# A change to a kernel

A Trainium2 kernel in Tile. Each change is traced through the code before it is run; then its result is given, and at the end why.

## The inputs

From the reference program:

~~~python
D_MODEL = 1024
BATCH = 1
SEQ = 256
DEPTH = 1
N_MEM = 256
HEAD_DIM = 64
FOX_HEADS = D_MODEL // HEAD_DIM
FOX_W = FOX_HEADS * HEAD_DIM
SB_HEADS = D_MODEL // HEAD_DIM
SB_W = SB_HEADS * HEAD_DIM
LRU_W = D_MODEL
LRU_BLOCKS = D_MODEL // HEAD_DIM
LRU_BW = LRU_W // LRU_BLOCKS
LRU_CONV = 4
LRU_C = 8.0
MEM_HEADS = 4
MEM_HD = D_MODEL // MEM_HEADS
MEM_W = MEM_HEADS * MEM_HD
N_BRANCH = 4
BRANCH_W = D_MODEL
D_FF = ((8 * D_MODEL // 3 + 255) // 256) * 256
FFN_CONV = 3
Q_BLOCK = 128
EPS = 1e-6
N_IN = 3 * FOX_W + FOX_HEADS + 2 * LRU_W + 3 * SB_W + MEM_W + N_BRANCH * D_MODEL
DEPTH_2 = 2
GRID_W = 64
CTX_LEN = 256
N_HEADS = 8
N_KV_HEADS = 2
HEAD_DIM_2 = 128
Q_PER_KV = N_HEADS // N_KV_HEADS
ROPE_THETA = 10000.0
GLA_HEADS = 4
GLA_DK = D_MODEL // 2 // GLA_HEADS
GLA_DV = D_MODEL // GLA_HEADS
GLA_RANK = 16
GLA_TAU = 16.0
GLA_CHUNK = 64
CONV_CH = D_MODEL
CONV_WIDTH = 31
D_FF_2 = -(-8 * D_MODEL // (3 * 256)) * 256
ALPHA = (2.0 * DEPTH_2) ** 0.25
def setup_inputs(seed=0):
    out = dict(first_inputs(seed))
    for name, value in second_inputs(seed + 1).items():
        if name != "x":
            out[name + "_2"] = value
    return out
def setup_inputs(seed=0):
    import zlib
    import numpy as np
    out = dict(_drawn_inputs(seed))
    spreads = {}
    factors = {'attn_norm_g': 6.676,
     'mem_norm_g': 8.0,
     'fox_q_norm_g': 8.0,
     'fox_k_norm_g': 8.0,
     'lru_conv_b': 5.65,
     'lru_b_a': 8.0,
     'lru_b_x': 8.0,
     'mem_q_norm_g': 8.0,
     'mem_k_norm_g': 8.0,
     'b_gate': 8.0,
     'ffn_norm_g': 4.93,
     'ffn_conv_b': 8.0,
     'ctx_2': 8.0,
     'c_ctx_2': 8.0,
     'b_ada_2': 6.706,
     'q_norm_2': 8.0,
     'k_norm_2': 8.0,
     'w_att_o_2': 7.4,
     'gla_w_a2_2': 8.0,
     'gla_b_a_2': 8.0,
     'gla_norm_2': 8.0,
     'conv_b_dw_2': 8.0,
     'conv_ln_g_2': 8.0,
     'conv_ln_b_2': 8.0}
    for name, (base, spread) in spreads.items():
        noise = np.random.default_rng([zlib.crc32(name.encode()), seed]).standard_normal(out[name].shape)
        drawn = base * np.exp(spread * noise) if base else spread * noise
        out[name] = jnp.asarray(drawn.astype(out[name].dtype))
    for name, factor in factors.items():
        out[name] = (out[name] * factor).astype(out[name].dtype)
    return out
~~~

## The kernel

This version passes the check below. Parts that the changes do not touch are left out, as marked.

~~~python
import math
from contextlib import ExitStack, contextmanager
import numpy as np
import concourse.bass as bass
import concourse.tile as tile
from concourse import mybir
F32 = mybir.dt.float32
F32R = mybir.dt.float32r
I32 = mybir.dt.int32
U8 = mybir.dt.uint8
AF = mybir.ActivationFunctionType
ALU = mybir.AluOpType
AX = mybir.AxisListType
P = 128
D = 1024
T = 256
KT = 8
FT = 22
EPS = 1e-6
ALPHA = 4.0 ** 0.25
# ... lines 21 to 33 left out
HALVES = ((6, 5), (6, 5))
WHOLE = ((8, 8, 6),)
# ... lines 36 to 48 left out
    for name, _, n in p:
# ... lines 50 to 71 left out
def _consts():
# ... lines 73 to 93 left out
    co, si = np.cos(ang).T, np.sin(ang).T
# ... lines 95 to 99 left out
        same = (i[:, None] // (2 * s)) == (i[None] // (2 * s))
# ... lines 101 to 103 left out
def _pack(x):
    ws = np.zeros((NUNITS, P, 1024), np.float32)
    def f(m):
        return m.reshape(KT, P, m.shape[1] // P, P).transpose(2, 1, 0, 3)
# ... lines 108 to 145 left out
    for l in range(2):
# ... lines 147 to 161 left out
        glu = col("glu")
# ... lines 163 to 213 left out
    w2 = np.zeros((2, 33, 2, 512), np.float32)
# ... lines 215 to 217 left out
        w2[l, 32] = x["gla_b_a_2"][l]
    def fm(a):
        return a.reshape(T, KT, P).transpose(2, 1, 0)
    tok = np.stack([fm(x["x"][0]), fm(x["mem"][0]), fm(x["ctx_2"][0])])
# ... lines 222 to 224 left out
class Builder:
    def __init__(self, tc, a, ctx):
        self.tc, self.nc, self.a, self.ctx = tc, tc.nc, a, ctx
        self.n_lo = 0
        ep = lambda **k: ctx.enter_context(tc.tile_pool(**k))
        self.cp = ep(name="cp", bufs=1)
        self.wp = ep(name="wp", bufs=3)
        self.mmp = ep(name="mmp", bufs=4, space=bass.MemoryType.PSUM)
        self.atp = ep(name="atp", bufs=3, space=bass.MemoryType.PSUM)
        self.stp = ep(name="stp", bufs=1, space=bass.MemoryType.PSUM)
    def act(self, out, in_, f=AF.Copy, **k):
        return self.nc.scalar.activation(out, in_, f, **k)
    def tt(self, out, a, b, op, eng=None):
        return (eng or self.nc.vector).tensor_tensor(out=out, in0=a, in1=b, op=op)
    def stt(self, out, a, s, b, op0, op1):
        return self.nc.vector.scalar_tensor_tensor(out=out, in0=a, scalar=s, in1=b, op0=op0, op1=op1)
    def ts(self, out, a, s1, s2, op0, op1=None, eng=None):
        kw = {} if op1 is None else {"op1": op1}
        return (eng or self.nc.vector).tensor_scalar(out=out, in0=a, scalar1=s1, scalar2=s2, op0=op0, **kw)
    def mm(self, out, l, r, start=True, stop=True, **k):
        return self.nc.tensor.matmul(out, lhsT=l, rhs=r, start=start, stop=stop, **k)
# ... lines 246 to 248 left out
    def pvc(self, n, i=0):
        o = PV[n][0] + i
        return self.pv[:, o:o + 1]
    def pvs(self, n):
        return self.pv[:, slice(*PV[n])]
    def cst(self, n):
        return self.cc[:, slice(*CC[n])]
    @contextmanager
    def pool(self, name, side=None):
        kw = {} if side is None else {"side": side}
        with self.tc.tile_pool(name=name, bufs=1, reuse_waits="tile", **kw) as p:
            yield p
    @contextmanager
    def phase(self, name, t1=6, t2=6, t4=0):
        old = getattr(self, "tmp", None)
        with self.pool(name) as p:
            self.tmp = (p, {"t1": t1, "t2": t2, "t4": t4})
            yield p
        self.tmp = old
    def t(self, name, w=T, rows=P):
        p, bufs = self.tmp
        tag = "t1" if w <= T else "t2" if w <= 512 else "t4"
        return p.tile([rows, w], F32, tag=tag, name=name, bufs=bufs[tag])
# ... lines 272 to 274 left out
        return self.atp.tile([P, 512], F32, tag="at", name=name)
    def st(self):
        return self.stp.tile([P, 512], F32, tag="st", name="st")
    def split(self, src, hi, lo, eng=None):
        self.act(hi, src)
        self.tt(lo, src, hi.bitcast(F32), ALU.subtract, eng or self.lo_eng())
    def psplit(self, ps, hi, lo):
        self.act(hi, ps)
        self.tt(lo, ps, hi.bitcast(F32), ALU.subtract)
    def unit(self, idx, n=1024):
        raw = self.wp.tile([P, 1024], F32, tag="raw", name="raw", bufs=3)
        self.nc.sync.dma_start(raw[:, :n], self.a["ws"][idx, :, :n])
        hi = self.wp.tile([P, 1024], F32R, tag="whi", name="whi", bufs=3)
# ... lines 288 to 290 left out
    def mm3(self, o, w, x, nk, xk, first=True, last=True):
# ... lines 292 to 300 left out
    def proj(self, name, n, h, N, evac, u0=0):
        g = 512 // N
        hh, hl = h
        for i in range(0, n, g):
            ps = self.mmp.tile([P, 512], F32, tag="mm", name="mm")
            m = min(g, n - i)
            for j in range(m):
                w = self.unit(POS[name] + u0 + i + j)
                self.mm3(ps[:, j * N:(j + 1) * N], w, (lambda k: hh[:, k], lambda k: hl[:, k]), KT, 0)
            evac(ps[:, :m * N], i)
    def proj_pair(self, name, ft, ha, hb, N):
        out = []
        ps = None
        for j, (hh, hl) in enumerate((ha, hb)):
            if N == 512 or j == 0:
                ps = self.mmp.tile([P, 512], F32, tag="mm", name="mm")
            o = ps[:, :N] if N == 512 else ps[:, j * N:(j + 1) * N]
            w = self.unit(POS[name] + 2 * ft + j)
            self.mm3(o, w, (lambda k, hh=hh: hh[:, k], lambda k, hl=hl: hl[:, k]), KT, 0)
            out.append(o)
        return out
    def proj_tok(self, name, cols, h, N, evac):
        hh, hl = h
        for c in range(cols // T):
            w = [self.unit(POS[name] + 2 * c + j) for j in range(2)]
            for t0 in range(0, N // P, 2):
                ps = self.mmp.tile([P, 512], F32, tag="mm", name="mm")
                for t in range(2):
                    o = ps[:, t * T:(t + 1) * T]
                    tok = slice((t0 + t) * P, (t0 + t + 1) * P)
                    n = 0
                    for x, part in ((hh, 0), (hl, 0), (hh, 1)):
                        for k in range(KT):
                            wk = w[k // 4][part][:, (k % 4) * T:(k % 4 + 1) * T]
                            self.mm(o, x[:, k, tok], wk, start=n == 0, stop=n == 23)
                            n += 1
                evac(ps, t0, c * T)
    def rsqrt(self, ps, w):
        v, r, t = self.t("nv", w), self.t("nr", w), self.t("nt", w)
        self.ts(v, ps, EPS, None, ALU.add)
        self.ts(r.bitcast(I32), v.bitcast(I32), -0.5, float(0x5F377000), ALU.mult, ALU.add)
        for c in (1.5009, 1.5000006):
            self.tt(t, r, r, ALU.mult)
            self.stt(t, t, -0.5, v, ALU.mult, ALU.mult)
            self.stt(r, t, c, r, ALU.add, ALU.mult)
        return r
    def mean(self, x):
        s = self.t("fsum")
        self.nc.vector.tensor_reduce(out=s, in_=x.rearrange("p f n -> p n f"), axis=AX.X, op=ALU.add)
# ... lines 350 to 382 stand in the diff
        prs = []
        for qt in range(2):
            ps = self.ps("lg")
            o = 0
            for seg in segs:
                n = seg[0].shape[-1]
                for c, (qc, kc) in enumerate(zip(q, seg)):
                    self.mm(ps[:, o:o + n], qc[:, qt * P:(qt + 1) * P], kc, start=c == 0, stop=c == len(q) - 1)
                o += n
            nm, sm, rs = self.col("nm"), self.col("sm"), self.col("rs")
            self.nc.vector.tensor_reduce(out=nm, in_=ps[:, :nk], axis=AX.X, op=ALU.max, negate=True)
            pr = self.t("pr", 512)
            self.act(pr[:, :nk], ps[:, :nk], AF.Exp, bias=nm, accum_out=sm)
            self.nc.vector.reciprocal(rs, sm)
            self.ts(pr[:, :nk], pr[:, :nk], rs, None, ALU.mult)
            prs.append(pr)
        pts = []
        for i in range(0, nkt, 2):
            ps = self.ps("pt")
            for kt in range(i, i + 2):
                for qt in range(2):
                    o = (kt - i) * T + qt * P
                    self.nc.tensor.transpose(ps[:, o:o + P], prs[qt][:, kt * P:(kt + 1) * P], self.cst("ident"))
            pt = self.t("ptsb", 512)
            (self.act if i == 0 else self.nc.vector.tensor_copy)(pt, ps)
            pts.append(pt)
        ov = self.ps("av")
        for d in range(nd):
            for kt in range(nkt):
                self.mm(ov[:, d * T:(d + 1) * T], vt(kt, d), pts[kt // 2][:, kt % 2 * T:kt % 2 * T + T], start=kt == 0,
                        stop=kt == nkt - 1)
        evac(ov)
    def block1(self, xt):
# ... lines 416 to 422 stand in the diff
            self.wl = bp.tile([P, 2, KT, P], F32, tag="wl", name="wl")
            nc.scalar.dma_start(self.wl, self.a["wl"])
            wr = self.t("wfr", P)
# ... lines 426 to 432 stand in the diff
            self.branch(1, h, y, acc, True)
            y = self.fox(h, s8, ybuf, bp)
            self.branch(0, h, y, acc, False)
            y = self.stick(h, s8, ybuf)
            self.branch(2, h, y, acc, False)
# ... lines 438 to 444 stand in the diff
            self.proj_tok("memv", D, mh, T, lambda ps, t0, c0: self.act(
                mv[:, :, c0:c0 + T], ps.rearrange("p (t c) -> p t c", t=2)))
            mq = s8("mq")
            self.proj("memq", 8, h, T, lambda ps, f: self.mem_norm(ps, mq[:, f:f + 2], self.mqg))
            y = ybuf("ymem")
            for hd in range(4):
                a, b = 2 * hd, 2 * hd + 1
                self.attend([mq[:, a], mq[:, b]], [[mk[:, a], mk[:, b]]], T,
                            lambda kt, d, hd=hd: mv[:, kt, hd * T + d * P:hd * T + (d + 1) * P], 2,
                            lambda ov, a=a, b=b: self.psplit(ov.rearrange("p (d n) -> p d n", d=2), y[0][:, a:b + 1],
                                                             y[1][:, a:b + 1]))
            self.branch(3, h, y, acc, False)
            mx = ybuf("mx")
            for f in range(KT):
                self.act(mx[0][:, f], acc[:, f], scale=0.5)
                self.stt(mx[1][:, f], acc[:, f], 0.5, mx[0][:, f].bitcast(F32), ALU.mult, ALU.subtract)
            self.proj("out", 8, mx, T, self.residual(xt))
# ... lines 462 to 469 stand in the diff
                self.act(gp[:, 2:], pg)
                c = self.t("cv")
                w = lambda i: self.pvc("fcw", i * FT + ft)
                self.ts(c, gp[:, 0:T], w(0), self.pvc("fcb", ft), ALU.mult, ALU.add)
                self.stt(c, gp[:, 1:1 + T], w(1), c, ALU.mult, ALU.add)
                self.stt(c, gp[:, 2:2 + T], w(2), c, ALU.mult, ALU.add)
                self.act(c, c, AF.Silu)
                return c
            res = self.residual(xt)
            self.ffn("gu", "dn", (hh, hl), T, WHOLE, hidden, lambda ps, f, si: res(ps, f), bp)
    def residual(self, xt):
        def f(ps, ft):
            self.tt(xt[:, ft:ft + 2], ps.rearrange("p (f n) -> p f n", n=T), xt[:, ft:ft + 2], ALU.add)
        return f
    def branch(self, n, h, y, acc, first):
        for ft in range(KT):
            pg, py = self.proj_pair(f"gb{n}", ft, h, y, T)
            t = self.t("gt")
            self.act(t, pg, AF.Tanh, bias=self.hbg[:, n * 8 + ft:n * 8 + ft + 1], scale=0.5)
# ... lines 489 to 493 left out
    def mem_norm(self, ps, out, g):
        raw, sq = self.t("hraw", 512), self.t("hsq", 512)
        self.act(raw, ps)
        self.act(sq, ps, AF.Square)
        st = self.st()
# ... lines 499 to 503 left out
    def lru(self, h, s8, ybuf, bp):
        nc = self.nc
        xc, ga = s8("xc"), s8("ga")
# ... lines 507 to 546 left out
    def fox(self, h, s8, ybuf, bp):
        nc = self.nc
        ps = self.st()
# ... lines 550 to 565 left out
        def ev(dst, g):
            def f(ps, ft):
                raw, sq = self.t("hraw", 512), self.t("hsq", 512)
                self.act(raw, ps)
                self.act(sq, ps, AF.Square)
                st = self.st()
                self.mm(st, self.cst("b64"), sq)
                r = self.rsqrt(st, 512)
                for half in range(2):
                    self.stt(dst[half][:, ft:ft + 2].rearrange("p f n -> p (f n)"), raw, g[:, half:half + 1], r,
                             ALU.mult, ALU.mult)
            return f
# ... lines 578 to 587 left out
        cm = self.cst("cmask")
        rows = ((0, P), (P, 384))
        for ft in range(KT):
# ... lines 591 to 617 left out
        self.act(out, out, AF.Exp, scale=-1.0)
        self.act(out, out, AF.Ln, bias=1.0)
    def av_pair(self, y, ft, v, pts):
        ov = self.ps("av")
        for kt in range(2):
# ... lines 623 to 645 left out
        for ft in range(KT):
# ... lines 647 to 667 left out
    def ffn(self, gu, dn, h, N, sets, hidden, down, bp):
        hb = 13 if N == 512 else 22
        base = POS[dn]
        ft = 0
        for si, chunks in enumerate(sets):
            nk = sum(chunks)
            hid = []
            for _ in range(nk):
                pg, pu = self.proj_pair(gu, ft, h, h, N)
# ... lines 677 to 685 left out
                ps = self.mmp.tile([P, 512], F32, tag="mm", name="mm")
# ... lines 687 to 695 left out
    def ada(self, l):
        nc = self.nc
        out = [self.cp.tile([P, 48], F32, tag=f"ada{l}{v}", name=f"ada{l}{v}") for v in range(2)]
        with self.phase(f"ada{l}", t1=2, t2=0):
            for g in range(6):
                ps = self.ps("ad")
                for k in range(KT):
                    raw = self.wp.tile([P, 1024], F32, tag="raw", name="wada", bufs=3)
# ... lines 704 to 712 left out
                for v in range(2):
                    src = pt[:, :T].rearrange("p (b j c) -> p j b c", b=2, j=4)[:, :, :, v]
                    o = PV[f"bada{l}"][0] + g * 8
                    self.tt(out[v][:, g * 8:(g + 1) * 8].rearrange("p (j b) -> p j b", b=2), src,
                            self.pv[:, o:o + 8].rearrange("p (j b) -> p j b", b=2), ALU.add)
                    if g in (1, 4):
                        c = out[v][:, g * 8:(g + 1) * 8]
                        self.ts(c, c, 1.0, None, ALU.add)
        return out
    def qk_norm(self, ps, w, out, g):
        raw, sq = self.t("hraw", 512)[:, :w], self.t("hsq", 512)[:, :w]
        self.act(raw, ps)
        self.act(sq, ps, AF.Square)
        st = self.st()[:, :w]
        self.mm(st, self.cst("i128"), sq)
        r = self.rsqrt(st, w)
        self.stt(out, raw, g, r, ALU.mult, ALU.mult)
    def rope(self, t):
        for i in range(0, t.shape[1], 2):
            x = t[:, i:i + 2]
            sw = self.t("rsw", 512).rearrange("p (f n) -> p f n", n=T)
            self.act(sw[:64], x[64:])
            self.act(sw[64:], x[:64])
            bc = lambda n_: self.cst(n_).unsqueeze(1).to_broadcast([P, 2, T])
# ... lines 737 to 786 stand in the diff
            for i in range(2):
                o, a = cum[:, d, i], e[:, i * T:(i + 1) * T]
                if d:
                    o, a = o[:, ::-1], a[:, ::-1]
# ... lines 791 to 797 stand in the diff
        q2 = self.t("q2", 512).rearrange("p (h n) -> p h n", h=2)
        self.ts(q2, qkp[:, :, 0], 2.0, None, ALU.mult)
        for li, sz in enumerate(LEVELS):
            nb = T // (2 * sz)
            F = self.t("gF", 1024).rearrange("p (h w n) -> p h w n", h=2, w=2)
            for i in range(2):
                v = lambda t: t.rearrange("p (b two s) -> p b two s", two=2, s=sz)
                B, C, FQ, FK = v(cum[:, 0, i]), v(cum[:, 1, i]), v(F[:, i, 0]), v(F[:, i, 1])
                sh = [P, nb, sz]
                br = B[:, :, 0, sz - 1:sz].to_broadcast(sh)
                cr = C[:, :, 1, 0:1].to_broadcast(sh)
                self.tt(FQ[:, :, 1], B[:, :, 1], br, ALU.subtract)
                self.tt(FQ[:, :, 0], C[:, :, 0], cr, ALU.subtract)
                self.tt(FK[:, :, 0], br, B[:, :, 0], ALU.subtract, nc.gpsimd)
                self.tt(FK[:, :, 1], cr, C[:, :, 1], ALU.subtract, nc.gpsimd)
            self.act(F, F, AF.Exp, scale=1.0 / 16.0)
            self.tt(F, F, qkp, ALU.mult)
# ... lines 815 to 821 left out
            elif sz == 64:
                self.act(am[:, :, 0::3], ps)
            else:
                nc.vector.copy_predicated(out=am[:, :, 0::3], mask=self.gmask(li), data=ps)
        ps = self.ps("ga").rearrange("p (h b n) -> p h b n", h=2, n=P)
        for i in range(2):
            for t in range(2):
                self.mm(ps[:, i, t], qkp[:, i, 1, t * P:(t + 1) * P], q2[:, i, t * P:(t + 1) * P])
        nc.vector.copy_predicated(out=am[:, :, 0::3], mask=self.gmask(0), data=ps)
        if S is not None:
            qb = self.t("qb", 1024).rearrange("p (d h n) -> p d h n", d=2, h=2)
            self.act(qb, cum, AF.Exp, scale=1.0 / 16.0)
            for d in range(2):
                self.tt(qb[:, d], qb[:, d], qkp[:, :, 0], ALU.mult)
        st = self.st()
        for i in range(2):
            hd = 2 * hp + i
            ov = self.ps("ov")
            for dv in range(2):
# ... lines 841 to 847 stand in the diff
                        self.mm(o, S[:, d, hd, dv * P:(dv + 1) * P], qb[:, d, i], start=False, stop=d == 1)
            sq = self.t("hsq", 512)
            self.act(sq, ov, AF.Square)
            self.act(qkp[:, i].rearrange("p d n -> p (d n)"), ov)
            for dv in range(2):
                self.mm(st[:, i * T:(i + 1) * T], self.cst("i256"), sq[:, dv * T:(dv + 1) * T], start=dv == 0,
                        stop=dv == 1)
        r = self.rsqrt(st, 512).rearrange("p (h n) -> p h n", h=2)
        for dv in range(2):
            o = qkp[:, :, dv]
# ... lines 858 to 864 stand in the diff
            self.tt(w[:, d], cum[:, d, :, e].to_broadcast([P, 2, T]), cum[:, d], ALU.subtract)
        self.act(w, w, AF.Exp, scale=1.0 / 16.0)
        for d in range(2):
            self.tt(w[:, d], w[:, d], qk[:, 2 * hp:2 * hp + 2, 1], ALU.mult)
        for i in range(2):
            hd = 2 * hp + i
            pt = self.ps("gt")
            for d in range(2):
                for jt in range(2):
                    c = (2 * d + jt) * P
                    nc.tensor.transpose(pt[:, c:c + P], w[:, d, i, jt * P:(jt + 1) * P], self.cst("ident"))
            kt = self.t("gkt", 512)
            self.act(kt, pt)
            ps = self.ps("gs").rearrange("p (d n) -> p d n", d=2)
# ... lines 879 to 1046 stand in the diff
        self.pv = cp.tile([P, NPV], F32, tag="pv", name="pv")
        nc.scalar.dma_start(self.pv, self.a["pv"])
        nc.scalar.dma_start(self.cc, self.a["cst"])
        self.gm = cp.tile([P, len(LEVELS), P], U8, tag="gm", name="gm")
# ... lines 1051 to 1056 left out
        for t, n in ((self.hbg, "bgate"), (self.hba, "lba"), (self.hbx, "lbx")):
            self.ts(t, self.pvs(n), 0.5, None, ALU.mult)
        self.spl, e = c("spl", 8), c("spe", 8)
        self.softplus_abs(e, self.pvs("lam"))
        self.ts(self.spl, self.pvs("lam"), 0.0, None, ALU.min)
        self.tt(self.spl, e, self.spl, ALU.subtract)
        self.ts(self.spl, self.spl, 4.0, None, ALU.mult)
        self.fqg = c("fqgs", 2)
        self.ts(self.fqg, self.pvs("fqg"), 0.125, None, ALU.mult)
        self.mqg = c("mqgs", 2)
        self.ts(self.mqg, self.pvs("mqg"), 1.0 / 16.0, None, ALU.mult)
        self.qns = c("qns", 2)
        for l in range(2):
            self.ts(self.qns[:, l:l + 1], self.pvc(f"qn{l}"), P ** -0.5, None, ALU.mult)
# ... lines 1071 to 1073 left out
        nc.gpsimd.memset(self.hm[64:, 1:2], 0.125)
        self.dwh = [c(f"dwh{l}", 248) for l in range(2)]
        for l in range(2):
            self.ts(self.dwh[l], self.pvs(f"dw{l}"), 0.5, None, ALU.mult)
# ... lines 1078 to 1088 stand in the diff
    def __getitem__(self, i):
        return self.t[i[1]]
def build(tc, a, out, stage="all"):
    nc = tc.nc
# ... lines 1093 to 1098 stand in the diff
        nc.sync.dma_start(xt, a["tok"][0])
        b.setup()
        if stage in ("all", "b1"):
            b.block1(xt)
        if stage == "b1":
            nc.sync.dma_start(out, xt)
# ... lines 1105 to 1137 stand in the diff
    import concourse.bacc as _bacc
    from concourse.bass_utils import run_bass_kernel_spmd as _run
    arrays = _pack({k: np.asarray(v) for k, v in inputs.items()})
    nc = _bacc.Bacc("TRN2", target_bir_lowering=False, num_devices=1)
    a = {k: nc.dram_tensor(f"in_{k}", v.shape, mybir.dt.from_np(v.dtype), kind="ExternalInput").ap()
# ... lines 1143 to 1148 left out
    return np.ascontiguousarray(got.transpose(2, 1, 0).reshape(1, T, D))
~~~

## The check

Each version is built for the chip and then run in the instruction-level simulator with its race detector on. The run must end, and the outputs must be finite and agree with the reference within bounds. A version can fail by a data race, a semaphore race, a deadlock, NaN or inf, wrong values, a read of memory that it has not written, or a refusal by the build. The simulator fills memory that was never written with NaN and refuses most reads of bytes that still belong to an earlier tile. Tile gives a tile its slot at its first write; tiles of one tag take their slots in the order in which the code first writes them, while other ready work may be reordered; a deadlock over slots is found when the kernel is built.

## Change 1, to the kernel above

~~~diff
--- before.py
+++ after.py
@@ -350,33 +350,35 @@
         ps = self.st()[:, :T]
         self.mm(ps, self.cst("i1024"), s)
         return ps
-    def mean_sq(self, x, p):
-        sq = p.tile([P, KT, T], F32, tag="sq", name="sq")
-        self.act(sq, x, AF.Square)
-        return self.mean(sq)
-    def rms_h(self, x, g, hh, hl, p):
-        r = self.rsqrt(self.mean_sq(x, p), T)
+    def mean_sq(self, x):
+        ps = self.st()[:, :T]
+        for f in range(KT):
+            sq = self.t("sq")
+            self.act(sq, x[:, f], AF.Square)
+            self.mm(ps, self.cst("i1024"), sq, start=f == 0, stop=f == KT - 1)
+        return ps
+    def rms_h(self, x, g, hh, hl):
+        r = self.rsqrt(self.mean_sq(x), T)
         for f in range(KT):
             t = self.t("ht")
             self.stt(t, x[:, f], self.pvc(g, f), r, ALU.mult, ALU.mult)
             self.split(t, hh[:, f], hl[:, f])
-    def ln_core(self, x, p, inplace=False):
+    def ln_core(self, x, xc):
         m = self.mean(x)
-        xc = x if inplace else p.tile([P, KT, T], F32, tag="xc", name="xc")
         self.tt(xc, x, m.unsqueeze(1).to_broadcast([P, KT, T]), ALU.subtract)
-        return xc, self.rsqrt(self.mean_sq(xc, p), T)
-    def modulate(self, x, sc, sh, hh, hl, p):
-        xc, r = self.ln_core(x, p)
+        return self.rsqrt(self.mean_sq(xc), T)
+    def modulate(self, x, xc, sc, sh, hh, hl):
+        r = self.ln_core(x, xc)
         for f in range(KT):
             t = self.t("ht")
             self.stt(t, xc[:, f], sc[:, f:f + 1], r, ALU.mult, ALU.mult)
             self.act(hh[:, f], t, AF.Identity, bias=sh[:, f:f + 1])
             self.stt(hl[:, f], t, sh[:, f:f + 1], hh[:, f].bitcast(F32), ALU.add, ALU.subtract)
-    def post(self, z, g, b, p):
-        xc, r = self.ln_core(z, p, True)
+    def post(self, z, g, b):
+        r = self.ln_core(z, z)
         for f in range(KT):
             t = self.t("ht")
-            self.stt(t, xc[:, f], self.pvc(g, f), r, ALU.mult, ALU.mult)
+            self.stt(t, z[:, f], self.pvc(g, f), r, ALU.mult, ALU.mult)
             self.act(z[:, f], t, AF.Identity, bias=self.pvc(b, f))
     def attend(self, q, segs, nk, vt, nd, evac):
         nkt = nk // P
@@ -416,7 +418,6 @@
         nc = self.nc
         with self.pool("b1") as bp, self.phase("b1t", t1=6, t2=8) as tp:
             s8 = lambda n: bp.tile([P, KT, T], F32, tag="s8", name=n, bufs=7)
-            big = SlotPool(s8)
             hh = bp.tile([P, KT, T], F32R, tag="hh", name="hh")
             hl = bp.tile([P, KT, T], F32R, tag="hl", name="hl")
             ybuf = lambda n: tuple(bp.tile([P, KT, T], F32R, tag="y" + q, name=n + q, bufs=2) for q in "hl")
@@ -426,7 +427,7 @@
             nc.scalar.dma_start(wr, self.a["wff"].rearrange("p k c -> p (k c)"))
             self.wff = [bp.tile([P, P], F32R, tag=f"wff{q}", name=f"wff{q}") for q in "hl"]
             self.split(wr, *self.wff, eng=nc.vector)
-            self.rms_h(xt, "attn_g", hh, hl, big)
+            self.rms_h(xt, "attn_g", hh, hl)
             h = (hh, hl)
             y = self.lru(h, s8, ybuf, bp)
             acc = bp.tile([P, KT, T], F32, tag="acc", name="acc")
@@ -438,7 +439,7 @@
             memt = s8("memt")
             nc.sync.dma_start(memt, self.a["tok"][1])
             mh = ybuf("mh")
-            self.rms_h(memt, "mem_g", *mh, big)
+            self.rms_h(memt, "mem_g", *mh)
             mk = s8("mk")
             self.proj("memk", 8, mh, T, lambda ps, f: self.mem_norm(ps, mk[:, f:f + 2], self.pvs("mkg")))
             mv = s8("mv").rearrange("p f n -> p (f n)").rearrange("p (t c) -> p t c", t=2)
@@ -462,8 +463,7 @@
         with self.pool("b1f") as bp, self.phase("b1ft", t1=10, t2=2) as tp:
             hh = bp.tile([P, KT, T], F32R, tag="hh", name="hh")
             hl = bp.tile([P, KT, T], F32R, tag="hl", name="hl")
-            with self.pool("b1n") as np_:
-                self.rms_h(xt, "ffn_g", hh, hl, np_)
+            self.rms_h(xt, "ffn_g", hh, hl)
             def hidden(ft, pg):
                 gp = bp.tile([P, 2 + T], F32, tag="gp", name="gp", bufs=3)
                 nc.gpsimd.memset(gp[:, :2], 0.0)
@@ -737,50 +737,40 @@
             self.tt(sw, sw, bc("sinx"), ALU.mult, self.nc.gpsimd)
             self.tt(x, x, bc("cosx"), ALU.mult)
             self.tt(x, x, sw, ALU.add)
-    def gla_in(self, l, h, N, qp, bp, with_q):
+    def gla_in(self, l, h, bp, with_q):
         nc = self.nc
-        ns = N // T
-        qk = [qp.tile([P, 4, 2, T], F32, tag=f"qk{s}", name=f"qk{s}") for s in range(ns)]
-        glr = bp.tile([P, N], F32, tag="glr", name="glr")
+        qk = bp.tile([P, 4, 2, T], F32, tag="C", name="qk")
+        glr = bp.tile([P, T], F32, tag="glr", name="glr")
         self.w2 = bp.tile([P, 2, 512], F32, tag="w2", name="w2")
         nc.gpsimd.memset(self.w2, 0.0)
         nc.scalar.dma_start(self.w2[:33], self.a["w2"][l])
         def ev_glr(ps, f):
             self.act(glr, ps)
             nc.gpsimd.memset(glr[32:33], 1.0)
-        self.proj(f"glr{l}", 1, h, N, ev_glr)
-        def ev(which, scale):
-            def f(ps, ft):
-                for j in range(ps.shape[-1] // T):
-                    fi, s = (ft + j, 0) if N == T else (ft, j)
-                    if which:
-                        self.act(qk[s][:, fi, which], ps[:, j * T:(j + 1) * T], scale=scale)
-                    else:
-                        self.ts(qk[s][:, fi, which], ps[:, j * T:(j + 1) * T], scale, None, ALU.mult)
-            return f
-        self.proj(f"kg{l}", 4, h, N, ev(1, 1.0))
+        self.proj(f"glr{l}", 1, h, T, ev_glr)
+        v3 = lambda ps: ps.rearrange("p (f n) -> p f n", n=T)
+        self.proj(f"kg{l}", 4, h, T, lambda ps, f: self.act(qk[:, f:f + 2, 1], v3(ps)))
         if with_q:
-            self.proj(f"qg{l}", 4, h, N, ev(0, P ** -0.5))
-        vg = bp.tile([P, 2 * ns, D], F32, tag="vg", name="vg")
-        self.proj_tok(f"vg{l}", D, h, N, lambda ps, t0, c0: self.act(
-            vg[:, t0:t0 + 2, c0:c0 + T], ps.rearrange("p (t c) -> p t c", t=2)))
+            self.proj(f"qg{l}", 4, h, T, lambda ps, f: self.act(qk[:, f:f + 2, 0], v3(ps), scale=P ** -0.5))
+        vg = bp.tile([P, 2, D], F32, tag="B", name="vg")
+        self.proj_tok(f"vg{l}", D, h, T, lambda ps, t0, c0: self.act(
+            vg[:, :, c0:c0 + T], ps.rearrange("p (t c) -> p t c", t=2)))
         return qk, vg, glr
-    def kv_in(self, l, h, N, bp):
-        kt = bp.tile([P, 2, N], F32, tag="kt", name="kt")
-        fl = kt.rearrange("p f n -> p (f n)")
-        self.proj(f"k{l}", 2, h, N, lambda ps, f: self.qk_norm(ps, 512, fl[:, f * N:f * N + 512], self.pvc(f"kn{l}")))
-        vt = bp.tile([P, N // P, T], F32, tag="vt", name="vt")
-        self.proj_tok(f"v{l}", T, h, N, lambda ps, t0, c0: self.act(
-            vt[:, t0:t0 + 2], ps.rearrange("p (t c) -> p t c", t=2)))
+    def kv_in(self, l, h, bp):
+        kt = bp.tile([P, 2, T], F32, tag="kt", name="kt")
+        self.proj(f"k{l}", 2, h, T, lambda ps, f: self.qk_norm(ps, 512, kt.rearrange("p f n -> p (f n)"),
+                                                               self.pvc(f"kn{l}")))
+        vt = bp.tile([P, 2, T], F32, tag="vt", name="vt")
+        self.proj_tok(f"v{l}", T, h, T, lambda ps, t0, c0: self.act(vt, ps.rearrange("p (t c) -> p t c", t=2)))
         return kt, vt
-    def gates_cum(self, glr, s, hp):
+    def gates_cum(self, glr, hp):
         nc = self.nc
         cum = self.t("cum", 1024).rearrange("p (d h n) -> p d h n", d=2, h=2)
         for d in range(2):
             ps = self.ps("gz")
             for i in range(2):
                 hd = 2 * hp + i
-                self.mm(ps[:, i * T:(i + 1) * T], self.w2[:, d, hd * P:(hd + 1) * P], glr[:, s * T:(s + 1) * T])
+                self.mm(ps[:, i * T:(i + 1) * T], self.w2[:, d, hd * P:(hd + 1) * P], glr)
             e = self.t("ge", 512)
             self.softplus_abs(e, ps)
             self.stt(e, ps, 0.0, e, ALU.min, ALU.subtract)
@@ -791,7 +781,7 @@
                 nc.vector.tensor_tensor_scan(out=o, data0=self.cst("ones"), data1=a, initial=0.0, op0=ALU.mult,
                                              op1=ALU.add)
         return cum
-    def gla_pair(self, l, s, hp, qk, vg, cum, S):
+    def gla_pair(self, l, hp, qk, vg, cum, S):
         nc = self.nc
         qkp = qk[:, 2 * hp:2 * hp + 2]
         am = self.t("am", 1024).rearrange("p (h b n) -> p h b n", h=2, n=P)
@@ -841,7 +831,7 @@
                 o = ov[:, dv * T:(dv + 1) * T]
                 c = hd * T + dv * P
                 for jt in range(2):
-                    self.mm(o, vg[:, 2 * s + jt, c:c + P], am[:, i, 2 * jt:2 * jt + 2].rearrange("p b n -> p (b n)"),
+                    self.mm(o, vg[:, jt, c:c + P], am[:, i, 2 * jt:2 * jt + 2].rearrange("p b n -> p (b n)"),
                             start=jt == 0, stop=jt == 1 and S is None)
                 if S is not None:
                     for d in range(2):
@@ -858,7 +848,7 @@
             self.stt(o, o, self.pvc(f"gn{l}", dv), r, ALU.mult, ALU.mult)
     def gmask(self, i):
         return self.gm[:, i].unsqueeze(1).unsqueeze(1).to_broadcast([P, 2, 2, P])
-    def gla_state(self, s, hp, qk, vg, cum, S):
+    def gla_state(self, hp, qk, vg, cum, S):
         nc = self.nc
         w = self.t("gw", 1024).rearrange("p (d h n) -> p d h n", d=2, h=2)
         for d, e in ((0, slice(T - 1, T)), (1, slice(0, 1))):
@@ -879,168 +869,134 @@
             for d in range(2):
                 for jt in range(2):
                     c = (2 * d + jt) * P
-                    self.mm(ps[:, d], kt[:, c:c + P], vg[:, 2 * s + jt, hd * T:(hd + 1) * T], start=jt == 0,
+                    self.mm(ps[:, d], kt[:, c:c + P], vg[:, jt, hd * T:(hd + 1) * T], start=jt == 0,
                             stop=jt == 1)
             self.act(S[:, :, hd], ps)
-    def ctx_memory(self, l, xt, ada, keep):
-        with self.pool(f"cm{l}") as bp, self.phase(f"cmt{l}", t1=6, t2=8, t4=3):
-            hh = bp.tile([P, KT, T], F32R, tag="hh", name="hh")
-            hl = bp.tile([P, KT, T], F32R, tag="hl", name="hl")
-            self.modulate(xt, ada[1][:, 8:16], ada[1][:, 0:8], hh, hl, bp)
-            qk, vg, glr = self.gla_in(l, (hh, hl), T, bp, bp, False)
-            kt, vt = self.kv_in(l, (hh, hl), T, keep)
+    def ctx_memory(self, l, x, xc, ada, bp, keep):
+        hh = bp.tile([P, KT, T], F32R, tag="hh", name="hh")
+        hl = bp.tile([P, KT, T], F32R, tag="hl", name="hl")
+        self.modulate(x, xc, ada[1][:, 8:16], ada[1][:, 0:8], hh, hl)
+        qk, vg, glr = self.gla_in(l, (hh, hl), bp, False)
+        kt, vt = self.kv_in(l, (hh, hl), keep)
+        S = keep.tile([P, 2, 4, T], F32, tag="ct", name="S")
+        for hp in range(2):
+            cum = self.gates_cum(glr, hp)
+            self.gla_state(hp, qk, vg, cum, S)
+        return kt, vt, S
+    def mix(self, l, x, xd, ada, mem, bp, keep, is_x):
+        nc = self.nc
+        hh = bp.tile([P, KT, T], F32R, tag="hh", name="hh")
+        hl = bp.tile([P, KT, T], F32R, tag="hl", name="hl")
+        h = (hh, hl)
+        self.modulate(x, x, ada[:, 8:16], ada[:, 0:8], hh, hl)
+        qk, vg, glr = self.gla_in(l, h, bp, True)
+        kt, vt = self.kv_in(l, h, bp if is_x else keep)
+        q = bp.tile([P, KT, T], F32, tag="A", name="q")
+        fl = q.rearrange("p f n -> p (f n)")
+        self.proj(f"q{l}", 8, h, T, lambda ps, f: self.qk_norm(ps, 512, fl[:, f * T:f * T + 512],
+                                                               self.qns[:, l:l + 1]))
+        if is_x:
+            ktc, vtc, S = mem
+            self.rope(kt)
+            self.rope(q)
+        else:
             S = keep.tile([P, 2, 4, T], F32, tag="S", name="S")
-            for hp in range(2):
-                cum = self.gates_cum(glr, 0, hp)
-                self.gla_state(0, hp, qk[0], vg, cum, S)
-        return kt, vt, S
-    def layer_mix(self, l, xs, ada, mem, spill, ca):
-        nc = self.nc
-        ns = 2 if mem is None else 1
-        N = ns * T
-        mods = [ada[1], ada[0]] if ns == 2 else [ada[0]]
-        isx = lambda s: s == ns - 1
-        cols = lambda s: slice(s * T, (s + 1) * T)
-        with self.pool(f"mx{l}") as bp:
-            hh = bp.tile([P, KT, N], F32R, tag="hh", name="hh")
-            hl = bp.tile([P, KT, N], F32R, tag="hl", name="hl")
-            h = (hh, hl)
-            with self.phase(f"ln{l}", t1=8) as p:
-                for s in range(ns):
-                    x = xs(s, p)
-                    self.modulate(x, mods[s][:, 8:16], mods[s][:, 0:8], hh[:, :, cols(s)], hl[:, :, cols(s)], p)
-                    spill(s, x)
-            q = bp.tile([P, KT, N], F32, tag="q", name="q")
-            with self.pool(f"mq{l}") as bq, self.phase(f"mqt{l}", t1=4, t2=8, t4=5):
-                qk, vg, glr = self.gla_in(l, h, N, bp, bq, True)
-                kt, vt = self.kv_in(l, h, N, bq)
-                fl = q.rearrange("p f n -> p (f n)")
-                self.proj(f"q{l}", 8, h, N, lambda ps, f: self.qk_norm(ps, 512, fl[:, f * N:f * N + 512],
-                                                                       self.qns[:, l:l + 1]))
-                sx = cols(ns - 1)
-                if mem is None:
-                    S = bq.tile([P, 2, 4, T], F32, tag="S", name="S")
-                    kc = [kt[:, j, 0:T] for j in range(2)]
-                    vc = lambda t, j: vt[:, t, j * P:(j + 1) * P]
-                else:
-                    ktc, vtc, S = mem
-                    kc = [ktc[:, j] for j in range(2)]
-                    vc = lambda t, j: vtc[:, t, j * P:(j + 1) * P]
-                self.rope(kt[:, :, sx])
-                self.rope(q[:, :, sx])
-                for s in range(ns):
-                    for hp in range(2):
-                        cum = self.gates_cum(glr, s, hp)
-                        if not isx(s):
-                            self.gla_state(s, hp, qk[s], vg, cum, S)
-                        self.gla_pair(l, s, hp, qk[s], vg, cum, S if isx(s) else None)
-                for s in range(ns):
-                    c = cols(s)
-                    for hd in range(KT):
-                        j = hd // 4
-                        own = lambda t, j=j, s=s: vt[:, 2 * s + t, j * P:(j + 1) * P]
-                        segs, nk, vf = [[kt[:, j, c]]], T, lambda t, d: own(t)
-                        if isx(s):
-                            segs, nk = [[kt[:, j, c]], [kc[j]]], 512
-                            vf = lambda t, d, j=j: own(t) if t < 2 else vc(t - 2, j)
-                        self.attend([q[:, hd, c]], segs, nk, vf, 1,
-                                    lambda ov, o=q[:, hd, c]: nc.vector.tensor_copy(o, ov[:, :T]))
-            with self.pool(f"my{l}") as by, self.phase(f"myt{l}", t1=6, t2=5):
-                self.mix_out(l, h, q, qk, N, xs, mods, by, ca(by))
-    def mix_out(self, l, h, q, qk, N, xs, mods, by, ca):
-        nc = self.nc
-        ns = N // T
-        v3 = lambda t_: t_.rearrange("p (s n) -> p s n", s=ns)
-        newy = lambda: tuple(Tiles([by.tile([P, N], F32R, tag="y" + c, name="y" + c, bufs=9) for _ in range(KT)])
+        for hp in range(2):
+            cum = self.gates_cum(glr, hp)
+            if not is_x:
+                self.gla_state(hp, qk, vg, cum, S)
+            self.gla_pair(l, hp, qk, vg, cum, S if is_x else None)
+        newy = lambda: tuple(Tiles([bp.tile([P, T], F32R, tag="y" + c, name="y" + c, bufs=12) for _ in range(KT)])
                              for c in "hl")
+        ya = newy()
+        for hd in range(KT):
+            j = hd // 4
+            c = slice(j * P, (j + 1) * P)
+            if is_x:
+                segs, nk = [[kt[:, j]], [ktc[:, j]]], 512
+                vf = lambda t, d, c=c: vt[:, t, c] if t < 2 else vtc[:, t - 2, c]
+            else:
+                segs, nk = [[kt[:, j]]], T
+                vf = lambda t, d, c=c: vt[:, t, c]
+            self.attend([q[:, hd]], segs, nk, vf, 1, lambda ov, hd=hd: self.psplit(ov[:, :T], ya[0][:, hd],
+                                                                                   ya[1][:, hd]))
+        ca = bp.tile([P, KT, T], F32, tag="D", name="ca")
         for ft in range(KT):
-            pg, pa = self.proj_pair(f"glu{l}", ft, h, h, N)
-            t = self.t("gt", N)
+            pg, pa = self.proj_pair(f"glu{l}", ft, h, h, T)
+            t = self.t("gt")
             self.act(t, pg, AF.Tanh, scale=0.5)
-            yp = by.tile([P, ns, T + 30], F32, tag="yp", name="yp", bufs=3)
-            nc.gpsimd.memset(yp[:, :, :15], 0.0)
-            nc.gpsimd.memset(yp[:, :, 15 + T:], 0.0)
-            self.stt(yp[:, :, 15:15 + T], v3(t), 1.0, v3(pa), ALU.add, ALU.mult)
-            o = v3(ca[:, ft])
+            yp = bp.tile([P, T + 30], F32, tag="yp", name="yp", bufs=8)
+            nc.gpsimd.memset(yp[:, :15], 0.0)
+            nc.gpsimd.memset(yp[:, 15 + T:], 0.0)
+            self.stt(yp[:, 15:15 + T], t, 1.0, pa, ALU.add, ALU.mult)
+            o = ca[:, ft]
             w = lambda i: self.dwh[l][:, i * 8 + ft:i * 8 + ft + 1]
-            self.ts(o, yp[:, :, 0:T], w(0), self.pvc(f"dwb{l}", ft), ALU.mult, ALU.add)
+            self.ts(o, yp[:, 0:T], w(0), self.pvc(f"dwb{l}", ft), ALU.mult, ALU.add)
             for i in range(1, 31):
-                self.stt(o, yp[:, :, i:i + T], w(i), o, ALU.mult, ALU.add)
-        ya = newy()
-        for f in range(KT):
-            self.split(q[:, f], ya[0][:, f], ya[1][:, f])
+                self.stt(o, yp[:, i:i + T], w(i), o, ALU.mult, ALU.add)
         acc = q
         def gated(n, y):
             for ft in range(KT):
-                pg, py = self.proj_pair(f"gb{n}_{l}", ft, h, y, N)
-                t = self.t("gt", N)
+                pg, py = self.proj_pair(f"gb{n}_{l}", ft, h, y, T)
+                t = self.t("gt")
                 self.act(t, pg, AF.Tanh, scale=0.5)
                 if n == 0:
                     self.stt(acc[:, ft], t, 1.0, py, ALU.add, ALU.mult)
                 else:
                     self.stt(t, t, 1.0, py, ALU.add, ALU.mult)
                     self.tt(acc[:, ft], acc[:, ft], t, ALU.add, nc.gpsimd)
+        sr = bp.tile([P, KT, T], F32, tag="sr", name="sr")
+        self.proj(f"r{l}", 8, h, T, lambda ps, f: self.act(sr[:, f:f + 2].rearrange("p f n -> p (f n)"), ps, AF.Silu))
         gated(0, ya)
         yg = newy()
-        def ev_r(ps, f):
-            for j in range(2):
-                fi, s = (f + j, 0) if N == T else (f, j)
-                t = self.t("sr")
-                self.act(t, ps[:, j * T:(j + 1) * T], AF.Silu)
-                self.tt(t, t, qk[s][:, fi // 2, fi % 2], ALU.mult, nc.gpsimd)
-                c = slice(s * T, (s + 1) * T)
-                self.split(t, yg[0][:, fi][:, c], yg[1][:, fi][:, c])
-        self.proj(f"r{l}", 8, h, N, ev_r)
+        for f in range(KT):
+            self.tt(sr[:, f], sr[:, f], qk[:, f // 2, f % 2], ALU.mult, nc.gpsimd)
+            self.split(sr[:, f], yg[0][:, f], yg[1][:, f])
         gated(1, yg)
         yc = newy()
-        for s in range(ns):
-            c = slice(s * T, (s + 1) * T)
-            xc, r = self.ln_core(ca[:, :, c], by, True)
-            for f in range(KT):
-                t = self.t("ht")
-                self.stt(t, xc[:, f], self.pvc(f"clg{l}", f), r, ALU.mult, ALU.mult)
-                self.act(t, t, AF.Silu, bias=self.pvc(f"clb{l}", f))
-                self.split(t, yc[0][:, f][:, c], yc[1][:, f][:, c])
+        r = self.ln_core(ca, ca)
+        for f in range(KT):
+            t = self.t("ht")
+            self.stt(t, ca[:, f], self.pvc(f"clg{l}", f), r, ALU.mult, ALU.mult)
+            self.act(t, t, AF.Silu, bias=self.pvc(f"clb{l}", f))
+            self.split(t, yc[0][:, f], yc[1][:, f])
         gated(2, yc)
+        z = bp.tile([P, KT, T], F32, tag="B", name="z")
+        nc.sync.dma_start(z, xd)
+        self.act(z, z, scale=ALPHA)
         mx = newy()
         for f in range(KT):
             self.act(mx[0][:, f], acc[:, f], scale=0.5)
             self.stt(mx[1][:, f], acc[:, f], 0.5, mx[0][:, f].bitcast(F32), ALU.mult, ALU.subtract)
-        x2 = [xs(s, None) for s in range(ns)]
         def ev_out(ps, f):
             for j in range(2):
-                fi, s = (f + j, 0) if N == T else (f, j)
-                self.stt(x2[s][:, fi], ps[:, j * T:(j + 1) * T], mods[s][:, 16 + fi:17 + fi], x2[s][:, fi],
+                self.stt(z[:, f + j], ps[:, j * T:(j + 1) * T], ada[:, 16 + f + j:17 + f + j], z[:, f + j],
                          ALU.mult, ALU.add)
-        self.proj(f"out{l}", 8, mx, N, ev_out)
-    def layer_ffn(self, l, xs, ada):
-        nc = self.nc
+        self.proj(f"out{l}", 8, mx, T, ev_out)
+        self.post(z, f"l1g{l}", f"l1b{l}")
+        return z, (kt, vt, S)
+    def layer_ffn(self, l, xs, mods, bp):
         ns = len(xs)
         N = ns * T
-        mods = [ada[1], ada[0]] if ns == 2 else [ada[0]]
-        with self.pool(f"ff{l}") as bp:
-            hh = bp.tile([P, KT, N], F32R, tag="hh", name="hh")
-            hl = bp.tile([P, KT, N], F32R, tag="hl", name="hl")
-            with self.phase(f"fl{l}", t1=8) as p:
-                for s in range(ns):
-                    self.post(xs[s], f"l1g{l}", f"l1b{l}", p)
-                    c = slice(s * T, (s + 1) * T)
-                    self.modulate(xs[s], mods[s][:, 32:40], mods[s][:, 24:32], hh[:, :, c], hl[:, :, c], p)
-                    self.act(xs[s], xs[s], scale=ALPHA)
-            with self.phase(f"fh{l}", t1=4, t2=4) as p:
-                def hidden(ft, pg):
-                    t = self.t("cv", N)
-                    self.act(t, pg, AF.Silu)
-                    return t
-                def down(ps, f, si):
-                    for j in range(2):
-                        fi, s = (f + j, 0) if N == T else (f, j)
-                        self.stt(xs[s][:, fi], ps[:, j * T:(j + 1) * T], mods[s][:, 40 + fi:41 + fi], xs[s][:, fi],
-                                 ALU.mult, ALU.add)
-                self.ffn(f"gu{l}", f"dn{l}", (hh, hl), N, HALVES if l == 0 else WHOLE, hidden, down, p)
-        with self.phase(f"fp{l}", t1=8) as p:
-            for s in range(ns):
-                self.post(xs[s], f"l2g{l}", f"l2b{l}", p)
+        hh = bp.tile([P, KT, N], F32R, tag="hh", name="hh")
+        hl = bp.tile([P, KT, N], F32R, tag="hl", name="hl")
+        for s in range(ns):
+            c = slice(s * T, (s + 1) * T)
+            xc = bp.tile([P, KT, T], F32, tag="xc", name="xc", bufs=ns)
+            self.modulate(xs[s], xc, mods[s][:, 32:40], mods[s][:, 24:32], hh[:, :, c], hl[:, :, c])
+            self.act(xs[s], xs[s], scale=ALPHA)
+        def hidden(ft, pg):
+            t = self.t("cv", N)
+            self.act(t, pg, AF.Silu)
+            return t
+        def down(ps, f, si):
+            for j in range(2):
+                fi, s = (f + j, 0) if N == T else (f, j)
+                self.stt(xs[s][:, fi], ps[:, j * T:(j + 1) * T], mods[s][:, 40 + fi:41 + fi], xs[s][:, fi],
+                         ALU.mult, ALU.add)
+        self.ffn(f"gu{l}", f"dn{l}", (hh, hl), N, HALVES if l == 0 else WHOLE, hidden, down, bp)
+        for s in range(ns):
+            self.post(xs[s], f"l2g{l}", f"l2b{l}")
     def setup(self):
         nc, cp = self.nc, self.cp
         self.cc = cp.tile([P, NCC], F32, tag="cc", name="cc")
@@ -1078,11 +1034,6 @@
         self.sc = cp.tile([P, KT, 32], F32, tag="sc", name="sc")
         nc.gpsimd.memset(self.sc, 0.0)
         self.act(self.sc[:, :, 0:2], self.pvs("c").rearrange("p (k v) -> p k v", v=2), AF.Silu)
-class SlotPool:
-    def __init__(self, f):
-        self.f = f
-    def tile(self, shape, dtype, tag, name):
-        return self.f(name)
 class Tiles:
     def __init__(self, t):
         self.t = t
@@ -1093,6 +1044,7 @@
     with ExitStack() as ctx:
         b = Builder(tc, a, ctx)
         dp = ctx.enter_context(tc.tile_pool(name="dp", bufs=1, space=bass.MemoryType.DRAM))
+        dram = lambda n: dp.tile([P, KT, T], F32, tag=n, name=n)
         right = ExitStack()
         rp = right.enter_context(b.pool("xp", "right"))
         xt = rp.tile([P, KT, T], F32, tag="xt", name="xt")
@@ -1105,33 +1057,36 @@
             right.close()
             return
         ada0 = b.ada(0)
-        xd = dp.tile([P, KT, T], F32, tag="xd", name="xd")
+        xd, cd, zd = dram("xd"), dram("cd"), dram("zd")
         nc.sync.dma_start(xd, xt)
-        both = []
-        def xs0(s, p):
-            if p is None:
-                v = both[0][:, :, s * T:(s + 1) * T]
-                nc.sync.dma_start(v, xd if s else a["tok"][2])
-                b.act(v, v, scale=ALPHA)
-                return v
-            if s:
-                return xt
-            t = p.tile([P, KT, T], F32, tag="ct", name="ct")
-            nc.sync.dma_start(t, a["tok"][2])
-            return t
-        def ca0(_):
-            rp2 = right.enter_context(b.pool("xp2", "right"))
-            both.append(rp2.tile([P, KT, 2 * T], F32, tag="both", name="both"))
-            return both[0]
-        b.layer_mix(0, xs0, ada0, None, lambda s, x: right.close() if s else None, ca0)
-        ct, xt = [both[0][:, :, s * T:(s + 1) * T] for s in range(2)]
-        b.layer_ffn(0, [ct, xt], ada0)
+        with b.pool("m0") as bp, b.phase("m0t", t1=5, t2=6, t4=4):
+            ct = bp.tile([P, KT, T], F32, tag="B", name="ct")
+            nc.sync.dma_start(ct, a["tok"][2])
+            z, mem = b.mix(0, ct, a["tok"][2], ada0[1], None, bp, bp, False)
+            nc.sync.dma_start(cd, z)
+            z, _ = b.mix(0, xt, xd, ada0[0], mem, bp, bp, True)
+            nc.sync.dma_start(zd, z)
+        right.close()
+        rp = right.enter_context(b.pool("xq", "right"))
+        ct = rp.tile([P, KT, T], F32, tag="ct", name="ct")
+        xt = rp.tile([P, KT, T], F32, tag="xt", name="xt")
+        nc.sync.dma_start(ct, cd)
+        nc.sync.dma_start(xt, zd)
+        with b.pool("f0") as bp, b.phase("f0t", t1=7, t2=4):
+            b.layer_ffn(0, [ct, xt], [ada0[1], ada0[0]], bp)
         ada1 = b.ada(1)
-        with b.pool("keep") as keep:
-            mem = b.ctx_memory(1, ct, ada1, keep)
-            b.layer_mix(1, lambda s, p: xt, ada1, mem, lambda s, x: b.act(x, x, scale=ALPHA),
-                        lambda p: p.tile([P, KT, T], F32, tag="ca", name="ca"))
-        b.layer_ffn(1, [xt], ada1)
+        with b.pool("m1") as bp, b.phase("m1t", t1=5, t2=6, t4=4):
+            xc = bp.tile([P, KT, T], F32, tag="B", name="xc")
+            mem = b.ctx_memory(1, ct, xc, ada1, bp, rp)
+            nc.sync.dma_start(xd, xt)
+            z, _ = b.mix(1, xt, xd, ada1[0], mem, bp, bp, True)
+            nc.sync.dma_start(zd, z)
+        right.close()
+        rp = right.enter_context(b.pool("xr", "right"))
+        xt = rp.tile([P, KT, T], F32, tag="xt", name="xt")
+        nc.sync.dma_start(xt, zd)
+        with b.pool("f1") as bp, b.phase("f1t", t1=7, t2=4):
+            b.layer_ffn(1, [xt], [ada1[0]], bp)
         nc.sync.dma_start(out, xt)
         right.close()
 def kernel(**inputs):
~~~

### Trace

1. The diff, in order.
- `mean_sq`/`rms_h`/`ln_core`/`modulate`/`post`: the pool argument goes. Squares become eight `t("sq")` tiles (tag t1) feeding one PSUM `st` accumulation. `xc` is supplied by the caller.
- `block1`: `SlotPool` and the `b1n` pool go.
- `gla_in`/`kv_in`/`gates_cum`/`gla_pair`/`gla_state`: one sequence only. `qk` has tag C, `vg` tag B, and `kt`, `vt` tags of those names with no `bufs`.
- `ctx_memory`: uses the caller's pools; `S` has tag "ct" in `keep`.
- `mix` replaces `layer_mix` and `mix_out`: tags hh, hl, A, B, C, D, S, sr, yh/yl (12), yp (8).
- `layer_ffn`: no pools of its own; `xc` has bufs=ns.
- `build`: pools m0, f0, m1, f1, DRAM tiles xd, cd, zd, and right pools xq, xr. In m0, `mix` runs twice.

2. `mean_sq`. Trip f=0: `sq` gets the square of x[:,0] and the matmul has start. At f=4, start and stop are both false. At f=7 there is stop. The result is [P,256] inside one bank of the `st` tile. Could slots jam? Each `sq` is read by one matmul only, so t1 slots return. `i1024` is the same constant that `mean` uses. One group is open in the bank, so no second start clears its bits; the Trainium skill's PSUM page ties clearing to a start in the same bank and quadrant. Closed.

3. `ln_core(x, x)`. `m` lies in the single `st` slot. It is read by the subtract, and then `mean_sq` takes `st` again. The subtract comes earlier and does not depend on the new `st`, so the slot frees. The subtract has one SBUF tensor and one PSUM tensor, and its output is elementwise on its own input. `r` uses nv, nr, nt; with t1=5, `r` stays live while `ht` rotates over the other four. Closed.

4. `block1`. `self.rms_h(xt, "attn_g", hh, hl)` and the `memt` call write the same hh/hl operands as before. Removed `sq` tiles only lighten tag s8. In `b1f`, t1=10 holds sq, nv, nr, nt and ht. Nothing is read unwritten.

5. `gla_in`. `ps` holds two features of 256, so `v3` gives [P,2,256] and `qk[:, f:f + 2, 1]` is [P,2,256]. For f=0 that is heads 0 and 1, for f=2 heads 2 and 3. `vg[:, :, c0:c0 + T]` is [P,2,256] for c0=0..768. `glr` [P,256] matches the `gates_cum` operand. Shapes close.

6. Tag B in m0, one slot of 8 KiB: ct, vg, z in the first `mix`, then vg, z in the second. Does `vg` wait on something later than itself? `ct` is last used in `modulate`, before `vg` is written. `z` waits on `vg`, last read in `gla_pair`. The second `vg` waits on the first `z`, whose last reader is `nc.sync.dma_start(cd, z)`. A forward chain each time.

7. Tags yh/yl, 12 slots each. `ya` takes 8, `yg[0..3]` takes 4, and `yg[4]` waits on `ya[0]`, read by `gated(0, ya)`, which is traced before the yg splits and needs no yg. `yc` and `mx` follow the same shape. Tags C, A and D in the second call wait only on readers of the first call. These chains end.

8. Tags kt, vt, S in m0. Who still reads the first call's tiles when the second call writes? The first call is `b.mix(0, ct, a["tok"][2], ada0[1], None, bp, bp, False)`. There, `kt, vt = self.kv_in(l, h, bp if is_x else keep)` gives `keep`, which is m0's `bp`. `kv_in` runs `kt = bp.tile([P, 2, T], F32, tag="kt", name="kt")`. `pool` opens with `bufs=1`, and this tile call names no bufs, so tag kt has exactly one slot; call it K. The first `kt` takes K.

9. That call returns `z, (kt, vt, S)`, and the tuple becomes `mem`. The second call is `b.mix(0, xt, xd, ada0[0], mem, bp, bp, True)`. With `is_x` true, `kv_in` gets `bp`, again m0. It makes a second tile of tag kt, first written by `qk_norm` through `stt(out, raw, g, r, ...)`. That write needs K, so it waits until every accessor of the first `kt` is done.

10. Accessors of the first `kt`: the second call unpacks `ktc, vtc, S = mem` and sets `segs, nk = [[kt[:, j]], [ktc[:, j]]], 512`. For hd=0, `attend` issues on PE the logits matmul from the new `kt[:, 0]`, then one from `ktc[:, 0]`. hd=3 is alike, and hd=4..7 use j=1 of both. The last reader of `ktc` is at hd=7, qt=1, well after the new `kt` must be written.

11. Can the `ktc` reads go ahead of the new `kt`? They take `q[:, hd]` of the second call, and on PE they stand after the matmul that reads the new `kt` in the same PSUM tile. Even under reordering, the logits tile, the `pr`/`ptsb` slots and `atp`'s three slots cannot retire while the own half is missing: `tensor_reduce` reads `ps[:, :nk]` with nk=512, both halves. Eight heads times two query tiles make 16 logits tiles against three `at` slots, so the hd=7 read of `ktc` cannot happen before hd=0 is reduced. hd=0 needs the new `kt`. The new `kt` needs K. K needs the hd=7 read. The cycle is closed.

12. Tag vt has the same cycle: `vt` has one slot, the second call's write waits on `vtc`, and `vtc[:, t - 2, c]` is read in the AV matmul after t=0,1 read the new `vt`. S has no such trouble, since only the `else` branch allocates it.

13. Layer 1: `ctx_memory(1, ct, xc, ada1, bp, rp)` puts kt, vt in `rp`, while `mix` puts its own in m1's `bp`: different pools. `S` with tag "ct" waits on `ct`, last read in `modulate`. Closed there; only m0 shares the pool.

14. Space in m0: tiles about 106 KiB, phase tags 5+12+16=33, right xt 8, plus wp and cp, whose sizes are partly left out. The total cannot be formed from the printed lines, so a refusal for space stays possible but is not shown.

15. Weighing: arithmetic, PSUM use and the remaining rotations hold. The kt cycle over a single slot is present on every schedule, and a slot cycle is found when the kernel is built, before any value is computed. The forecast is a deadlock over tag "kt" (and "vt") of pool m0 in the second `mix`.

Verdict before the run: it deadlocks (chance of passing: 3 in 100).

### Result

The version deadlocked.

~~~text
DeadlockException: Deadlock detected!
Tile z_19019 (needed by I-19020, InstDMACopy from kernel.py::965) is waiting for a slot of tag 'B' of pool 'm0' (bufs=1); all of that tag's slots are held by vg_14773.
Tile vt_15102 (needed by I-15164, InstActivation from kernel.py::236) is waiting for a slot of tag 'vt' (without tag= or offset=, a tile's tag is its name) of pool 'm0' (bufs=1); all of that tag's slots are held by vt_10219.
Tile kt_15022 (needed by I-15101, InstTensorScalarPtr from kernel.py::240) is waiting for a slot of tag 'kt' (without tag= or offset=, a tile's tag is its name) of pool 'm0' (bufs=1); all of that tag's slots are held by kt_10139.
Tile whi_17525 (needed by I-17527, InstActivation from kernel.py::236) is waiting for a slot of tag 'whi' (without tag= or offset=, a tile's tag is its name) of pool 'wp' (bufs=3); all of that tag's slots are held by whi_17363, whi_17427, whi_17491.
Tile raw_17617 (needed by I-17618, InstDMACopy from kernel.py::286) is waiting for a slot of tag 'raw' (without tag= or offset=, a tile's tag is its name) of pool 'wp' (bufs=3); all of that tag's slots are held by raw_17523, raw_17553, raw_17587.
If the tiles on a line above must be live at the same time, raise bufs= for their tag or give some of them another tag.
  line 1100, in kernel: with tile.TileContext(nc) as tc:
~~~

## Trying a fix

Steps 8 to 11 found this for kt and step 12 for vt: kt_15022 and vt_15102 wait in pool m0 for the single slots held by kt_10139 and vt_10219, the context tiles in `mem`. The context pair needs tags of its own there.

~~~diff
--- before.py
+++ after.py
@@ -757,9 +757,9 @@
             vg[:, :, c0:c0 + T], ps.rearrange("p (t c) -> p t c", t=2)))
         return qk, vg, glr
-    def kv_in(self, l, h, bp):
-        kt = bp.tile([P, 2, T], F32, tag="kt", name="kt")
+    def kv_in(self, l, h, bp, c=""):
+        kt = bp.tile([P, 2, T], F32, tag="kt" + c, name="kt" + c)
         self.proj(f"k{l}", 2, h, T, lambda ps, f: self.qk_norm(ps, 512, kt.rearrange("p f n -> p (f n)"),
                                                                self.pvc(f"kn{l}")))
-        vt = bp.tile([P, 2, T], F32, tag="vt", name="vt")
+        vt = bp.tile([P, 2, T], F32, tag="vt" + c, name="vt" + c)
         self.proj_tok(f"v{l}", T, h, T, lambda ps, t0, c0: self.act(vt, ps.rearrange("p (t c) -> p t c", t=2)))
         return kt, vt
@@ -891,5 +891,5 @@
         self.modulate(x, x, ada[:, 8:16], ada[:, 0:8], hh, hl)
         qk, vg, glr = self.gla_in(l, h, bp, True)
-        kt, vt = self.kv_in(l, h, bp if is_x else keep)
+        kt, vt = self.kv_in(l, h, bp if is_x else keep, "" if is_x else "c")
         q = bp.tile([P, KT, T], F32, tag="A", name="q")
         fl = q.rearrange("p f n -> p (f n)")
~~~

The context tiles take tags ktc and vtc, so the second `mix` writes kt and vt without waiting for them, and the B, whi and raw waits should clear behind it. The price is 4 KiB in m0: about 151 KiB with phase and xt, no more than the printed tiles of `block1` take beside the same wp and cp. A second deadlock or a wrong value in code not reached before remains the main risk. Chance of passing: 86 in 100.

The patched version passed the check.

The run confirms that separate tags for the context `kt` and `vt` end the deadlock, and that no second fault stood behind it; the version was not run on a chip. The patch cures the fault and adds no order. It gives up 4 KiB per partition in `m0`: 4 + 105.9 + 33 + 8 makes 150.9 KiB, against 151 KiB of printed tiles in `block1`. Layer 1 keeps its two pools and needed no mending.

## Why change 1 failed

The deciding rule is in the message's closing advice: when tiles of one tag in one pool must be live at the same time and outnumber its slots, raise `bufs` or give some of them another tag; layer 1 keeps its two pairs in different pools instead. The returned `mem` makes both pairs live while `attend` runs.

The old kernel was protected because `layer_mix` called `kv_in` once, with N=512 in layer 0, so one tile held both sequences. In layer 1 the context pair lay in `keep`, apart from the pair in `bq`.

The waits on `z`, `whi` and `raw` were knock-on stalls: none was edited, and they went with the cycle.

On a chip. The build stops while the instructions are being ordered, so no program exists and nothing reaches a chip.

The trace in hindsight. Steps 8 to 11 decided it for `kt`, and step 12 for `vt`; they hold. Recounted: 105.9 KiB of m0 tiles, 33 KiB of phase tiles, 16 logits tiles against three `at` slots. Step 14 left space open because the sizes of `cp` and `wp` are partly left out; the patched version, with 4 KiB more in m0, settles that. The rotations of steps 6 and 7 and layer 1's pools in step 13 also stand in the patched version. The message lists tag B too, but as a second `z` waiting on the second `vg`, stalled behind the cycle.

To carry over. When a change turns one pass over two sequences into two calls of a helper, list the tiles the first call returns. For each, count the tiles of its tag in its pool. If the second call must hold more new ones at once than the tag has free slots, and the returned tile's last read depends on the writes of all those, the slots deadlock.
